# A change to a kernel

A Trainium2 kernel in raw Bass. Each change is traced through the code before it is run; then its result is given, and at the end why.

## The inputs

From the reference program:

~~~python
D_MODEL = 2048
BATCH = 1
SEQ = 512
DEPTH = 1
HEAD_DIM = 64
ATTN_GROUPS = ((128, 1), (512, 4), (2048, 16))
N_ATTN_GROUPS = len(ATTN_GROUPS)
ATTN_HEADS_PER_GROUP = 8
ATTN_HEADS = N_ATTN_GROUPS * ATTN_HEADS_PER_GROUP
ATTN_WIDTH = ATTN_HEADS * HEAD_DIM
ATTN_OUT_WIDTH = ATTN_HEADS_PER_GROUP * HEAD_DIM
ALIBI_MAX_BIAS = 8.0
RWKV_HEADS = 16
RWKV_WIDTH = RWKV_HEADS * HEAD_DIM
DECAY_LORA = 64
ICLR_LORA = 64
GATE_LORA = 160
N_DIRS = 2
N_BRANCHES = 2
RWKV_IN_WIDTH = 3 * RWKV_WIDTH + DECAY_LORA + ICLR_LORA + GATE_LORA
IN_WIDTH = 3 * ATTN_WIDTH + RWKV_IN_WIDTH + N_BRANCHES * D_MODEL
FFN_HIDDEN = -(-8 * D_MODEL // (3 * 256)) * 256
RMS_EPS = 1e-6
GN_EPS = 64e-5
L2_EPS = 1e-12
NEG_INF = -1e30
kernel_name = 'hybrid_dilated_attn_rwkv7_swiglu'
_drawn_inputs = setup_inputs
def setup_inputs(seed: int = 0) -> dict:
    key = jax.random.key(seed)
    ks = jax.random.split(key, 26)
    f32 = jnp.float32
    def nrm(k, shape, scale):
        return jax.random.normal(k, shape, f32) * scale
    L, C = DEPTH, RWKV_WIDTH
    ramp = jnp.linspace(-6.0, -1.0, C, dtype=f32)
    return {
        'x': nrm(ks[0], (BATCH, SEQ, D_MODEL), 1.0),
        'norm1_w': 1.0 + nrm(ks[1], (L, D_MODEL), 0.05),
        'w_in': nrm(ks[2], (L, D_MODEL, IN_WIDTH), D_MODEL ** -0.5),
        'b_gate': nrm(ks[3], (L, N_BRANCHES, D_MODEL), 0.1),
        'q_norm_w': 1.0 + nrm(ks[4], (L, HEAD_DIM), 0.05),
        'k_norm_w': 1.0 + nrm(ks[5], (L, HEAD_DIM), 0.05),
        'shift_mu_prev': jax.random.uniform(ks[6], (L, RWKV_IN_WIDTH), f32, 0.0, 0.5),
        'shift_mu_next': jax.random.uniform(ks[7], (L, RWKV_IN_WIDTH), f32, 0.0, 0.5),
        'decay_w0': ramp + nrm(ks[8], (L, N_DIRS, C), 0.1),
        'decay_w2': nrm(ks[9], (L, N_DIRS, DECAY_LORA, C), 0.5 * DECAY_LORA ** -0.5),
        'iclr_a0': nrm(ks[10], (L, N_DIRS, C), 0.1),
        'iclr_a2': nrm(ks[11], (L, N_DIRS, ICLR_LORA, C), 0.5 * ICLR_LORA ** -0.5),
        'gate_g2': nrm(ks[12], (L, GATE_LORA, C), GATE_LORA ** -0.5),
        'k_k': 0.85 + nrm(ks[13], (L, C), 0.05),
        'k_a': 1.0 + nrm(ks[14], (L, C), 0.05),
        'r_k': nrm(ks[15], (L, RWKV_HEADS, HEAD_DIM), 0.1),
        'ln_x_w': 1.0 + nrm(ks[16], (L, C), 0.05),
        'ln_x_b': nrm(ks[17], (L, C), 0.02),
        'w_branch_attn': nrm(ks[18], (L, ATTN_OUT_WIDTH, D_MODEL), ATTN_OUT_WIDTH ** -0.5),
        'w_branch_rwkv': nrm(ks[19], (L, C, D_MODEL), C ** -0.5),
        'w_out': nrm(ks[20], (L, D_MODEL, D_MODEL), D_MODEL ** -0.5),
        'norm2_w': 1.0 + nrm(ks[21], (L, D_MODEL), 0.05),
        'w_ffn_gate': nrm(ks[22], (L, D_MODEL, FFN_HIDDEN), D_MODEL ** -0.5),
        'w_ffn_up': nrm(ks[23], (L, D_MODEL, FFN_HIDDEN), D_MODEL ** -0.5),
        'w_ffn_down': nrm(ks[24], (L, FFN_HIDDEN, D_MODEL), FFN_HIDDEN ** -0.5),
    }
def setup_inputs(seed=0):
    import zlib
    import numpy as np
    out = dict(_drawn_inputs(seed))
    spreads = {}
    factors = {'b_gate': 4.112,
     'q_norm_w': 8.0,
     'k_norm_w': 8.0,
     'decay_w2': 4.689,
     'iclr_a0': 4.052,
     'k_k': 4.098,
     'k_a': 2.991,
     'ln_x_w': 3.573,
     'ln_x_b': 8.0}
    for name, (base, spread) in spreads.items():
        noise = np.random.default_rng([zlib.crc32(name.encode()), seed]).standard_normal(out[name].shape)
        drawn = base * np.exp(spread * noise) if base else spread * noise
        out[name] = __import__('jax').numpy.asarray(drawn.astype(out[name].dtype))
    for name, factor in factors.items():
        out[name] = (out[name] * factor).astype(out[name].dtype)
    return out
~~~

## The kernel

This version passes the check below. Parts that the changes do not touch are left out, as marked.

~~~python
from contextlib import ExitStack
import numpy as np
import concourse.bass as bass
from concourse import mybir
F32 = mybir.dt.float32
F32R = mybir.dt.float32r
ALU = mybir.AluOpType
ACT = mybir.ActivationFunctionType
AX = mybir.AxisListType
P = 128
SEQ, D_MODEL = 512, 2048
TT = SEQ // P
KD = D_MODEL // P
# ... lines 14 to 23 left out
KF = FFN // P
# ... lines 25 to 51 left out
def two_faced(nc, ctx, name, shape):
    with nc.sbuf_tensor(name + "_rounded", shape, F32R) as rounded:
        pass
    return rounded, ctx.enter_context(nc.sbuf_tensor(name + "_plain", shape, F32))
def weight_stream(nc, ctx, g, tag=""):
# ... lines 57 to 59 left out
    g.w_landed = [nc.alloc_semaphore(f"w_landed{s}{tag}") for s in range(2)]
    g.w_hi_ready = nc.alloc_semaphore(f"w_hi_ready{tag}")
    g.w_lo_ready = nc.alloc_semaphore(f"w_lo_ready{tag}")
    g.w_used = nc.alloc_semaphore(f"w_used{tag}")
    g.out_ready = nc.alloc_semaphore(f"out_ready{tag}")
    g.out_stored = [nc.alloc_semaphore(f"out_stored{s}{tag}") for s in range(2)]
class Step:
    def __init__(self, c, it=0, per=0, outer=0, outer_per=0, loads=0):
        self.c, self.it, self.per, self.outer, self.outer_per = c, it, per, outer, outer_per
        self.slot, self.loads = c % 2, loads
    def count(self, back=0):
        return self.outer * self.outer_per + self.it * self.per + (self.c - back + 1)
    def slot_count(self, back=0):
        return (self.outer * (8 * self.outer_per) + self.it * (8 * self.per)
                + 16 * ((self.c - back) // 2 + 1 + self.loads))
def load_slab(sp, g, n, parts):
    if n.c >= 2:
        sp.wait_ge(g.w_lo_ready, n.count(2))
    at = 0
    for i, (k, view) in enumerate(parts):
        ins = sp.dma_start(g.w_raw[n.slot][:, at:at + k, :], view)
        ins.then_inc(g.w_landed[n.slot], 16)
        at += k
def split_hi(act, g, n, k, dmas=None):
    act.wait_ge(g.w_landed[n.slot], n.slot_count() if dmas is None else dmas)
    if n.c >= 2:
        act.wait_ge(g.w_used, n.count(2))
    act.copy(g.w_hi[n.slot][:, 0:k, :], g.w_raw[n.slot][:, 0:k, :]).then_inc(g.w_hi_ready, 1)
def split_lo(pool, g, n, k):
    pool.wait_ge(g.w_hi_ready, n.count())
    if n.c >= 2:
        pool.wait_ge(g.w_used, n.count(2))
    pool.tensor_tensor(g.w_lo[n.slot][:, 0:k, :], g.w_raw[n.slot][:, 0:k, :],
                       g.w_hi[n.slot][:, 0:k, :].bitcast(F32), ALU.subtract).then_inc(g.w_lo_ready, 1)
def products(pe, g, n, ks, bank, hi, lo, start=True, stop=True):
# ... lines 95 to 104 left out
def phase_setup(nc, g, a, xt):
    with ExitStack() as ctx:
        sb = lambda n, s, d=F32: ctx.enter_context(nc.sbuf_tensor(n, s, d))
        ps = lambda n, s: ctx.enter_context(nc.psum_tensor(n, s, F32))
# ... lines 109 to 153 left out
        with nc.Block() as block:
# ... lines 155 to 227 left out
            def _(dve):
# ... lines 229 to 231 left out
                dve.tensor_scalar(ms[:, :], ssq[:, :], 1.0 / D_MODEL, RMS_EPS, ALU.mult, ALU.add).then_inc(ms_ready, 1)
# ... lines 233 to 240 left out
                dve.tensor_tensor(param(g, "c_self", 0, 27), param(g, "mu_prev", 0, 27), param(g, "mu_next", 0, 27),
                                  ALU.add).then_inc(par_ready, 1)
                dve.wait_ge(par_ready, 3)
                dve.tensor_scalar(param(g, "c_self", 0, 27), param(g, "c_self", 0, 27), -1.0, 1.0, ALU.mult,
                                  ALU.add).then_inc(par_ready, 1)
# ... lines 246 to 255 left out
                for k in range(KD):
# ... lines 257 to 259 left out
                    dve.tensor_tensor(g.h_lo[:, k, :], h_f32[:, k % 2, :], g.h_hi[:, k, :].bitcast(F32),
                                      ALU.subtract).then_inc(hl_ready, 1)
def phase_project(nc, g, a, zt):
# ... lines 263 to 274 left out
    with ExitStack() as ctx:
        sb = lambda n, s, d=F32: ctx.enter_context(nc.sbuf_tensor(n, s, d))
        ps = lambda n, s: ctx.enter_context(nc.psum_tensor(n, s, F32))
        sem = nc.alloc_semaphore
        bank = [ps(f"bank{i}", [P, SEQ]) for i in range(2)]
# ... lines 280 to 286 left out
        s_sb, y, t_sb = (sb(n, [P, SEQ]) for n in ("n_s", "n_y", "n_t"))
# ... lines 288 to 311 left out
        with nc.Block() as block:
            @block.sync
            def _(sp):
# ... lines 315 to 326 left out
                def bonus_loads(row, so_far):
                    sp.wait_ge(b_ready, so_far)
                    for k, first in enumerate((ROW_RKV, ROW_RKV + RW, ROW_RKV + 2 * RW, ROW_IC, ROW_IC + RW)):
                        sp.dma_start(b_in[:, k, :], zt[bass.ds(row + first, P), :]).then_inc(b_landed, 16)
                def bonus_store(row, count):
                    sp.wait_ge(b_ready, count)
                    sp.dma_start(zt[bass.ds(row + ROW_BONUS, P), :], bonus[:, :]).then_inc(b_stored, 16)
                def turn(base, i, row0, freed, counted, ahead, kk=False, norms=0, pair=None):
                    def store(j):
                        st = Step(base + j, i, UN)
                        sp.wait_ge(freed, st.count() - counted)
                        sp.dma_start(zt[bass.ds(i * (UN * P) + (row0 + j * P), P), :],
                                     out[st.slot][:, :]).then_inc(g.out_stored[st.slot], 16)
                        if kk:
                            sp.wait_ge(normed, i * UN + (norms - 24 + j + 1))
                            sp.dma_start(zt[bass.ds(i * (UN * P) + (ROW_KK + (norms - 24 + j) * P), P), :],
# ... lines 343 to 354 left out
                def section(base, n, col0, row0, freed, counted, then, kk=False, norms=0, pairs=False):
                    with sp.Fori(0, n // UN - 1) as i:
                        turn(base, i, row0, freed, counted,
                             [w_in[:, :, bass.ds(i * (UN * P) + (col0 + (j + 3) * P), P)] for j in range(UN)], kk, norms, 0 if pairs else None)
# ... lines 359 to 374 left out
            def _(act):
                split_hi(act, g, Step(2), KD)
# ... lines 377 to 380 left out
                for c in range(2):
                    split_hi(act, g, Step(SA0 + c), KD)
# ... lines 383 to 392 left out
                for base, n, kind, _, _, norms, w, _ in SECTIONS:
                    with act.Fori(0, n // UN) as i:
                        def square(j):
                            st = Step(base + j, i, UN)
                            if w == "k_k":
                                act.wait_ge(g.out_ready, st.count() - C0)
                                act.activation(sq[j % 2][:, :], out[st.slot][:, :], ACT.Square,
                                               scale=g.params[:, bass.ds(i * UN + (PARAMS["k_k"][0] + j), 1)]).then_inc(sq_ready, 1)
                            else:
                                act.wait_ge(drained, st.count() - C0)
# ... lines 403 to 406 left out
                        for j in range(UN):
                            if w:
                                square(j)
                            split_hi(act, g, Step(base + j + 2, i, UN), KD)
# ... lines 411 to 414 left out
                def mix(st, row_tile):
                    act.wait_ge(g.w_used, st.count())
                    act.wait_ge(g.out_stored[st.slot], st.slot_count(2) - 16 * (C0 // 2 + (0 if st.slot else 1)))
                    act.activation(out[st.slot][:, :], bank[st.slot][:, :], ACT.Sigmoid, bias=row_tile).then_inc(mix_ready, 1)
                with act.Fori(0, ND // UN - 1) as i:
                    for j in range(UN):
                        mix(Step(SD0 + j, i, UN), g.params[:, bass.ds(i * UN + (PARAMS["b_gate"][0] + j), 1)])
                        split_hi(act, g, Step(SD0 + j + 2, i, UN), KD)
                for j in range(ND - UN, ND):
                    mix(Step(SD0 + j), param(g, "b_gate", j))
                    if j + 2 < ND:
                        split_hi(act, g, Step(SD0 + j + 2), KD)
            @block.gpsimd
            def _(pool):
                split_lo(pool, g, Step(2), KD)
                with pool.Fori(0, (SD0 - C0) // UN) as i:
                    for j in range(UN):
                        split_lo(pool, g, Step(C0 + j, i, UN), KD)
                with pool.Fori(0, ND // UN) as i:
                    for j in range(UN):
                        split_lo(pool, g, Step(SD0 + j, i, UN), KD)
                        if j == 2:
                            pool.wait_ge(b_landed, i * 80 + 80)
                            pool.tensor_tensor(b_in[:, 3, :], b_in[:, 3, :], b_in[:, 4, :], ALU.add).then_inc(ic_sum, 1)
            @block.tensor
            def _(pe):
                for c in range(C0):
# ... lines 442 to 444 left out
                    products(pe, g, Step(c), [(k, k) for k in range(KD)], bank[c % 2][:, :], g.h_hi, g.h_lo).then_inc(g.w_used, 1)
# ... lines 446 to 458 left out
                def one(st, freed, base):
                    pe.wait_ge(g.w_lo_ready, st.count())
                    if freed is not None:
                        pe.wait_ge(freed, st.count(2) - base)
                    products(pe, g, st, [(k, k) for k in range(KD)], bank[st.slot][:, :], g.h_hi, g.h_lo).then_inc(g.w_used, 1)
# ... lines 464 to 468 left out
                def slabs(base, i, w, norms, first=False):
                    for j in range(UN):
                        one(Step(base + j, i, UN), None if first and j < 2 else drained, C0)
# ... lines 472 to 484 left out
                for j in range(UN):
                    one(Step(SD0 + j), *((drained, C0) if j < 2 else (mix_ready, SD0)))
                bonus_sums(0, 0)
                with pe.Fori(0, ND // UN - 1) as i:
                    for j in range(UN):
                        one(Step(SD0 + UN + j, i, UN), mix_ready, SD0)
                    bonus_sums(i, 1)
            @block.vector
            def _(dve):
                def shift(src, dst, ti, rows=P, it=None):
                    def pr(name):
                        if it is None:
                            return param(g, name, ti)[0:rows, :]
                        return g.params[0:rows, bass.ds(it * UN + (PARAMS[name][0] + ti), 1)]
# ... lines 499 to 503 left out
                    dve.scalar_tensor_tensor(out=dst[0:rows, 1:SEQ], in0=src[0:rows, 0:SEQ - 1], scalar=pr("mu_prev"),
                                             in1=dst[0:rows, 1:SEQ], op0=ALU.mult, op1=ALU.add).then_inc(sem_c, 1)
                    dve.wait_ge(sem_c, cnt(2))
                    shifted[0] += 2
                    return dve.scalar_tensor_tensor(out=dst[0:rows, 0:SEQ - 1], in0=src[0:rows, 1:SEQ], scalar=pr("mu_next"),
                                                    in1=dst[0:rows, 0:SEQ - 1], op0=ALU.mult, op1=ALU.add)
                for c, rows in enumerate((P, P, 32)):
                    dve.wait_ge(g.w_used, c + 1)
                    shift(bank[c % 2], lora[:, c, :], 24 + c, rows).then_inc(lora_ready, 1)
                def slot_free(st):
                    dve.wait_ge(g.out_stored[st.slot], st.slot_count(2) - 16 * (C0 // 2 + (0 if st.slot else 1)))
                K = 5
                def drain(st, first):
                    dve.wait_ge(g.w_used, st.count())
                    if not first:
                        dve.wait_ge(g.out_ready, st.count(2) - C0)
                    dve.tensor_copy(raw[st.slot][:, :], bank[st.slot][:, :]).then_inc(drained, 1)
                def norm(base, i, j, norms, w, first):
# ... lines 522 to 530 left out
                    else:
                        dve.tensor_scalar(s_sb[:, :], nbank[j % 2][:, :], 1.0 / HEAD_DIM, RMS_EPS, ALU.mult, ALU.add).then_inc(s_ready, 1)
                    dve.wait_ge(root, i * UN + (norms + j + 1))
                    rsqrt_newton(link, dve, y[:, :], t_sb[:, :], s_sb[:, :])
                    link(dve.tensor_tensor(y[:, :], y[:, :], t_sb[:, :], ALU.mult))
                    if w == "k_k":
                        if not first:
                            dve.wait_ge(kk_stored[st.slot], i * (8 * UN) + 16 * ((norms - 24 + j) // 2))
                        dve.scalar_tensor_tensor(out=kk_out[st.slot][:, :], in0=out[st.slot][:, :],
                                                 scalar=g.params[:, bass.ds(i * UN + (PARAMS["k_k"][0] + (norms - 24) + j), 1)],
# ... lines 541 to 546 left out
                def turn(base, i, kind, norms, w, tile, first=False):
                    for j in range(UN):
                        st = Step(base + j, i, UN)
                        drain(st, first and j < 2)
                        if kind != "norm":
# ... lines 552 to 556 left out
                            dve.wait_ge(drained, st.count() - C0)
# ... lines 558 to 575 left out
                with dve.Fori(0, NPAIR) as i:
                    def par(name):
                        return g.params[:, bass.ds(i + PARAMS[name][0], 1)]
                    dve.wait_ge(ic_sum, i + 1)
                    dve.tensor_scalar(b_t[:, :], b_in[:, 3, :], -2.0, par("k_a"), ALU.add, ALU.mult).then_inc(b_chain, 1)
                    dve.wait_ge(b_chain, i * 2 + 1)
                    dve.scalar_tensor_tensor(out=b_t[:, :], in0=b_t[:, :], scalar=2.0, in1=b_in[:, 1, :],
                                             op0=ALU.add, op1=ALU.mult).then_inc(b_chain, 1)
# ... lines 584 to 590 left out
CH = 64
NCH = SEQ // CH
NQ = 4
# ... lines 594 to 613 left out
def scan_masks(pool, g, made_masks):
    c = [0]
    def count(ins):
        ins.then_inc(made_masks, 1)
        c[0] += 1
    count(pool.memset(g.seg[:, :], 1.0))
    for s in range(2):
        count(pool.memset(g.tri[s][:, :], 1.0))
    count(pool.memset(g.same[:, :, :], 1.0))
    pool.wait_ge(made_masks, c[0])
    sv = g.seg[:, :].rearrange("p (q c) -> p q c", c=CH)
    count(pool.affine_select(out=sv, in_=sv, compare_op=ALU.not_equal, fill=0.0, base=0,
                             pattern=[[0, NQ], [1, CH]], channel_multiplier=0))
    for s in range(2):
        sign = 1 if s == 0 else -1
        for j, op in enumerate((ALU.is_gt, ALU.is_ge)):
            v = g.tri[s][:, j * P:(j + 1) * P]
            count(pool.affine_select(out=v, in_=v, compare_op=op, fill=0.0, base=0,
                                     pattern=[[sign, P]], channel_multiplier=-sign))
    for l in range(LEVELS + 2):
        b = 1 << l
        v = g.same[:, l, :].rearrange("p (n b) -> p n b", b=b)
        count(pool.affine_select(out=v, in_=v, compare_op=ALU.is_ge, fill=0.0, base=0,
                                 pattern=[[-b, P // b], [0, b]], channel_multiplier=1))
    pool.wait_ge(made_masks, c[0])
    for l in range(LEVELS + 2):
        b = 1 << l
        v = g.same[:, l, :].rearrange("p (n b) -> p n b", b=b)
        count(pool.affine_select(out=v, in_=v, compare_op=ALU.is_ge, fill=0.0, base=b - 1,
                                 pattern=[[b, P // b], [0, b]], channel_multiplier=-1))
    pool.wait_ge(made_masks, c[0])
    count(pool.tensor_tensor(g.lvl[:, :, :], g.same[:, 1:LEVELS + 2, :], g.same[:, 0:LEVELS + 1, :], ALU.subtract))
def phase_scan(nc, g, zt, yt):
    with ExitStack() as ctx:
# ... lines 648 to 650 left out
        bank = [[ctx.enter_context(nc.psum_tensor(f"sbank{s}{b}", [P, NQ, P], F32)) for b in range(4)] for s in S2]
# ... lines 652 to 689 left out
        with nc.Block() as block:
            @block.gpsimd
            def _(pool):
# ... lines 693 to 698 left out
                with pool.Fori(0, NCH) as i:
                    for h in H2:
                        it = i * 2 + h
                        for s in S2:
# ... lines 703 to 707 left out
                            pool.tensor_tensor(xt[s][:, :, :], xt[s][:, :, :], eye, ALU.add).then_inc(pool_done[s], 1)
                            pool.tensor_tensor(x[s][:, :, :], x[s][:, :, :], eye, ALU.add).then_inc(pool_done[s], 1)
# ... lines 710 to 717 left out
            def _(sp):
                def load(s, h, at, first=False):
                    rows = lambda base: zt[base + h * (NQ * P):base + (h + 1) * (NQ * P), bass.ds(at, CH)].rearrange("(q p) c -> p q c", p=P)
# ... lines 721 to 729 left out
                def store(s, h, i, at):
                    sp.wait_ge(taken_by["act"][s], i * (2 * N_EV["act"]) + (h * N_EV["act"] + taken("y")[1]))
                    sp.dma_start(yt[s, h * NQ * P:(h + 1) * NQ * P, bass.ds(at, CH)].rearrange("(q p) c -> p q c", p=P),
# ... lines 733 to 752 left out
            def _(act):
                def exponents(i, h):
                    it = i * 2 + h
                    for s in S2:
# ... lines 757 to 760 left out
                        last = CH - 1 if s == 0 else 0
                        act.activation(g_end[s][h][:, :], cum[s][:, :, last], ACT.Exp).then_inc(exp_done[s], 1)
                def stages(i, h, ahead):
                    it = i * 2 + h
                    for name, b, e in SCAN_STAGES:
# ... lines 766 to 769 left out
                        for s in S2:
                            act.wait_ge(pe_done[s], it * N_PE + made(name))
                            src = bank[s][b]
# ... lines 773 to 780 left out
                def turn(i, last):
                    stages(i, 0, (i, 1))
                    stages(i, 1, None if last else (i + 1, 0))
# ... lines 784 to 788 left out
            def _(dve):
# ... lines 790 to 794 left out
                def decays(i, h):
                    it = i * 2 + h
                    for s in S2:
# ... lines 798 to 803 left out
                        dve.scalar_tensor_tensor(out=W(kd[s]), in0=W(ic_in[s][h]), scalar=-1.0, in1=ka,
                                                 op0=ALU.add, op1=ALU.mult).then_inc(prep_chain[s], 1)
                        dve.wait_ge(prep_chain[s], pc(1))
                        dve.tensor_tensor_scan(cum[s][:, :, :].rearrange("p q c -> p (q c)"), seg[:, :],
                                               lw[s][:, :, :].rearrange("p q c -> p (q c)"), 0.0,
                                               ALU.mult, ALU.add).then_inc(prep_chain[s], 1)
                        dve.tensor_tensor(W(b0[s]), W(kk_in[s][h]), W(ic_in[s][h]), ALU.mult).then_inc(prep_chain[s], 1)
                        dve.wait_ge(prep_chain[s], pc(3))
                        if s == 0:
                            dve.tensor_tensor(W(ex[s]), W(cum[s]), W(lw[s]), ALU.subtract).then_inc(exp_in[s], 1)
                        else:
                            total = cum[s][:, :, CH - 1:CH].broadcast_to([P, NQ, CH])
                            dve.tensor_tensor(W(ex[s]), total, W(cum[s]), ALU.subtract).then_inc(prep_chain[s], 1)
                            dve.wait_ge(prep_chain[s], pc(5))
                            dve.tensor_tensor(W(cum[s]), W(ex[s]), W(lw[s]), ALU.add).then_inc(exp_in[s], 1)
                        dve.scalar_tensor_tensor(out=W(kd[s]), in0=W(kd[s]), scalar=1.0, in1=W(k_in[s][h]),
                                                 op0=ALU.add, op1=ALU.mult).then_inc(prep_chain[s], 1)
                def operands(i, h):
                    it = i * 2 + h
                    for s in S2:
# ... lines 824 to 826 left out
                        for e in range(2):
# ... lines 828 to 833 left out
                            ins = dve.tensor_tensor(kb[r, :, c], kd[s][r], e_inv[s][r], ALU.mult)
                        ins.then_inc(prep_ready[s], 1)
                def stages(i, h, ahead):
                    it = i * 2 + h
                    for name, b, e in SCAN_STAGES:
# ... lines 839 to 844 left out
                        for s in S2:
                            src = bank[s][b]
# ... lines 847 to 854 left out
                            elif name[0] == "u":
                                dve.wait_ge(pool_done[s], it * (N_POOL + 2) + 4)
                                dve.tensor_tensor(xt[s][:, :, :], xt[s][:, :, :], src[:, :, :], ALU.add).then_inc(taken_by["dve"][s], 1)
                            elif name == "m":
                                wait_taken(dve, s, it, "w")
                                dve.tensor_tensor(w2[s][:, :, :], w_sb[s][:, :, :], src[:, :, :], ALU.add).then_inc(taken_by["dve"][s], 1)
                            elif name == "sa":
                                dve.tensor_copy(sa[s][:, :, :], src[:, :, :]).then_inc(taken_by["dve"][s], 1)
                            else:
                                st = state[s][h]
                                dve.tensor_tensor(tn[s][:, :, :], st[:, :, :], src[:, :, :], ALU.add).then_inc(tn_added[s], 1)
# ... lines 866 to 868 left out
                def turn(i, last):
                    stages(i, 0, (i, 1))
                    stages(i, 1, None if last else (i + 1, 0))
# ... lines 872 to 877 left out
            def _(pe):
                with pe.Fori(0, NCH) as i:
                    for h in H2:
# ... lines 881 to 884 left out
                        for name, b, _ in SCAN_STAGES:
                            for s in S2:
                                ar, bb, kb, vb, st = ar_bd[s][h], b_bd[s][h], k_bd[s][h], v_bd[s][h], state[s][h]
                                o = bank[s][b]
# ... lines 889 to 948 left out
def rsqrt_newton(eng_wait, dve, y, t, s):
# ... lines 950 to 952 left out
    eng_wait(dve.tensor_scalar(t, t, -0.5, 1.5, ALU.mult, ALU.add))
def windows(t):
    return min(max(P * t - 64, 0), SEQ - 2 * P)
def phase_attention(nc, g, zt):
# ... lines 957 to 959 left out
    with ExitStack() as ctx:
# ... lines 961 to 992 left out
        with nc.Block() as block:
# ... lines 994 to 1027 left out
            def _(sp):
                with sp.Fori(0, NP) as j:
                    sp.wait_ge(sc_done, j * NU)
                    for gr in range(3):
                        for dst, base in ((q_sb, 0), (k_sb, ATTN_WIDTH), (v_sb, 2 * ATTN_WIDTH)):
                            row = j * P + (ROW_ATTN + base + gr * ATTN_HPG * HEAD_DIM)
                            sp.dma_start(dst[gr][:, :], zt[bass.ds(row, P), :]).then_inc(landed, 16)
# ... lines 1035 to 1113 left out
            def _(dve):
# ... lines 1115 to 1119 left out
                with dve.Fori(0, NP) as j:
                    def soft(u):
# ... lines 1122 to 1125 left out
                        sl = slope[:, gr, bass.ds(j * 2 + e, 1)]
                        parts = ([(0, 1, 0), (1, 3, 1), (3, 4, 2)] if gr == 0 else [(0, 4, 2 + gr)])
                        for a0, a1, dj in parts:
                            ins = dve.scalar_tensor_tensor(out=s_sb[u % 2][:, a0:a1, 0:nk],
                                                           in0=dist[:, dj:dj + 1, 0:nk].broadcast_to([P, a1 - a0, nk]), scalar=sl,
                                                           in1=sc_ps[u % 2][:, a0:a1, 0:nk], op0=ALU.mult, op1=ALU.add)
                        ins.then_inc(biased, 1)
                        dve.wait_ge(biased, j * NU + (u + 1))
                        m = mx_all[gr][:, bass.ds(j * 2 + e, 1), :]
# ... lines 1135 to 1137 left out
                    def file(u):
                        gr, e = U[u]
                        dve.wait_ge(exp_done, j * NU + (u + 1))
                        dve.tensor_copy(dn_all[gr][:, bass.ds(j * 2 + e, 1), :].rearrange("p a t -> p (a t)"), den[u % 2][:, :]).then_inc(den_c, 1)
                        dve.wait_ge(pv_done, j * NU + (u + 1))
                        r = slice(64 * e, 64 * e + 64)
                        o = u_all[gr][r, bass.ds(j, 1), :].rearrange("p a n -> p (a n)")
# ... lines 1145 to 1156 left out
def phase_combine(nc, ctx, g, mx_all, dn_all, u_all, sel, sc_ps, pt_ps, pv_ps, vt_ps):
# ... lines 1158 to 1175 left out
    with nc.Block() as block:
# ... lines 1177 to 1201 left out
        def _(pool):
            for j in range(H // 2):
                pool.wait_ge(oh_ready, j + 1)
                pool.tensor_tensor(g.oa_lo[:, j, :], oa_f[:, j, :], g.oa_hi[:, j, :].bitcast(F32), ALU.subtract).then_inc(ol_ready, 1)
        @block.vector
        def _(dve):
# ... lines 1208 to 1221 left out
            for gr in range(3):
                dve.tensor_tensor(m_row[gr][:, :], m_row[gr][:, :], m_top[:, :], ALU.subtract).then_inc(m_sub, 1)
# ... lines 1224 to 1226 left out
            link(dve.tensor_tensor(total[:, :], d_row[0][:, :], d_row[1][:, :], ALU.add))
            link(dve.tensor_tensor(total[:, :], total[:, :], d_row[2][:, :], ALU.add))
# ... lines 1229 to 1239 left out
            for j in range(H // 2):
                dve.tensor_tensor(u_all[0][:, j, :], u_all[0][:, j, :], u_all[1][:, j, :], ALU.add).then_inc(rows_ready, 1)
                dve.wait_ge(rows_ready, 6 + j + 1)
                dve.tensor_tensor(oa_f[:, j, :], u_all[0][:, j, :], u_all[2][:, j, :], ALU.add).then_inc(o_ready, 1)
def phase_output(nc, g, a, zt, yt, xt, out):
# ... lines 1245 to 1251 left out
    NBLK = 4
    HB = KF // NBLK
    SB, SO, SF = KD, 2 * KD, 3 * KD
    PER = 2 * HB + KD
    with ExitStack() as ctx:
        sem = nc.alloc_semaphore
        bank = [ctx.enter_context(nc.psum_tensor(f"f_bank{i}", [P, SEQ], F32)) for i in range(8)]
        hid, plain = two_faced(nc, ctx, "hid", [P, 2 * HB, SEQ])
        hid_hi, hid_lo = hid[:, 0:HB, :], hid[:, HB:2 * HB, :]
# ... lines 1261 to 1270 left out
        sq_sum, s_sb, y, t_sb = (g.after_oa[:, i, :] for i in range(4))
        sq = [g.after_oa[:, 4 + i, :] for i in range(2)]
        h2f = [g.after_oa[:, 6 + i, :] for i in range(2)]
        sig, act_f = sq
        x2 = g.x2
        act_hi, act_lo = g.act_hi, g.act_lo
        (merged_ready, mhi_ready, mlo_ready, part_ready, gated, mix_used, x2_ready, sq_ready, sq_added, sq_summed, s_ready, root, chain,
         h2_ready, h2hi_ready, h2lo_ready, sig_ready, gs_ready, hid_ready, hhi_ready, hlo_ready, turned, staged) = (sem("f_" + n) for n in (
             "merged_ready", "mhi_ready", "mlo_ready", "part_ready", "gated", "mix_used", "x2_ready", "sq_ready", "sq_added", "sq_summed",
             "s_ready", "root", "chain", "h2_ready", "h2hi_ready", "h2lo_ready", "sig_ready", "gs_ready", "hid_ready",
             "hhi_ready", "hlo_ready", "turned", "staged"))
# ... lines 1282 to 1294 left out
        def gate_up(b, i, j):
            return Step(SF + j, i, 2, b, PER)
        def down(b, i, j):
            return Step(SF + 2 * HB + j, i, 2, b, PER)
        def one(v):
            return v.rearrange("p a n -> p (a n)")
        with nc.Block() as block:
            @block.sync
            def _(sp):
                def mix_load(j, br, m):
                    sp.dma_start(mix[j], zt[bass.ds(m * P + (ROW_MIX + br * D_MODEL), P), :]).then_inc(mix_landed[j], 16)
# ... lines 1306 to 1321 left out
                with sp.Fori(0, KD // 2) as i:
                    for j in range(2):
                        load_slab(sp, g, branch(i, j), [(KB, w_b[:, :, bass.ds(i * (2 * P) + j * P, P)])])
# ... lines 1325 to 1328 left out
                with sp.Fori(0, KD // 2) as i:
                    for j in range(2):
                        load_slab(sp, g, outp(i, j), [(KD, w_o[:, :, bass.ds(i * (2 * P) + j * P, P)])])
                    sp.wait_ge(x2_ready, i * 2)
                    for j in range(2):
                        sp.dma_start(xin[j], xt[bass.ds(i * (2 * P) + j * P, P), :]).then_inc(xin_landed[j], 16)
                with sp.Fori(0, NBLK) as b:
                    with sp.Fori(0, HB) as i:
                        for j, w in enumerate((w_g, w_u)):
                            load_slab(sp, g, gate_up(b, i, j), [(KD, w[:, :, bass.ds(b * (HB * P) + i * P, P)])])
                    with sp.Fori(0, KD // 2) as i:
                        for j in range(2):
                            load_slab(sp, g, down(b, i, j), [(HB, w_d[:, bass.ds(b * HB, HB), bass.ds(i * (2 * P) + j * P, P)])])
# ... lines 1342 to 1347 left out
            def _(pe):
                def attn_slab(m):
# ... lines 1350 to 1352 left out
                    products(pe, g, Step(m), [(k, k) for k in range(KA)], bank[m % 2][:, :], g.oa_hi, g.oa_lo).then_inc(g.w_used, 1)
                for p in range(NP):
# ... lines 1355 to 1357 left out
                    pe.matmul(bank[4 + p % 2][:, :], g.head_ones[:, :], wkv[:, p, :], start=True, stop=True).then_inc(mean_made, 1)
# ... lines 1359 to 1361 left out
                for p in range(NP):
                    pe.wait_ge(gsq_ready, p + 1)
                    ins = pe.matmul(bank[6][0:2 * NP, :], to_heads[:, p, :], gsq[p % 2], start=p == 0, stop=p == NP - 1)
# ... lines 1365 to 1368 left out
                for p in range(NP):
                    if p >= 2:
                        pe.wait_ge(gn_chain, p - 1)
                    pe.matmul(bank[4 + p % 2][:, :], from_heads[:, p, :], gy, start=True, stop=True).then_inc(bc_made, 1)
                    attn_slab(8 + p)
                pe.wait_ge(olo_ready, NP)
                def slabs(step, first, freed, i, K, banks, hi, lo):
                    for j in range(2):
                        st = step(i, first + j)
                        pe.wait_ge(g.w_lo_ready, st.count())
                        if first:
                            pe.wait_ge(freed, i * 2 + (j + 1))
                        products(pe, g, st, [(k, k) for k in range(K)], bank[banks + j][:, :], hi, lo).then_inc(g.w_used, 1)
# ... lines 1382 to 1386 left out
                with pe.Fori(0, KD // 2 - 1) as i:
                    slabs(outp, 2, x2_ready, i, KD, 4, act_hi, act_lo)
                pe.wait_ge(sq_added, KD)
                pe.matmul(bank[2][:, :], g.all_ones[:, :], sq_sum, start=True, stop=True).then_inc(sq_summed, 1)
                pe.wait_ge(h2lo_ready, KD)
                with pe.Fori(0, NBLK) as b:
                    with pe.Fori(0, HB) as i:
                        for j in range(2):
                            st = gate_up(b, i, j)
                            pe.wait_ge(g.w_lo_ready, st.count())
                            pe.wait_ge(hid_ready if j else gs_ready, b * HB + i)
                            products(pe, g, st, [(k, k) for k in range(KD)], bank[6 + j][:, :], act_hi, act_lo).then_inc(g.w_used, 1)
                    with pe.Fori(0, KD // 2) as i:
                        for j in range(2):
                            st = down(b, i, j)
                            pe.wait_ge(g.w_lo_ready, st.count())
                            pe.wait_ge(hlo_ready, b * HB + HB)
                            pe.wait_ge(x2_ready, b * KD + i * 2 + (KD + j - 1))
                            products(pe, g, st, [(k, k) for k in range(HB)], bank[j][:, :], hid_hi, hid_lo).then_inc(g.w_used, 1)
                for n in range(KD):
                    t, q = n % TT, n // TT
                    pe.wait_ge(x2_ready, KD + (NBLK - 1) * KD + 4 * q + 4)
                    if n >= 2:
                        pe.wait_ge(staged, n - 1)
                    for m in range(4):
                        ins = pe.transpose(bank[2 + n % 2][:, m * P:(m + 1) * P], x2[:, 4 * q + m, t * P:(t + 1) * P], g.ident[:, :])
                    ins.then_inc(turned, 1)
            @block.scalar
            def _(act):
                for m in range(2):
                    split_hi(act, g, Step(m), KA)
                for p in range(NP):
# ... lines 1419 to 1422 left out
                    if p < 2:
                        split_hi(act, g, Step(2 + p), KA)
                for m in range(4, 6):
                    split_hi(act, g, Step(m), KA)
                act.wait_ge(gs_done, 1)
                act.activation(gy, gs, ACT.Sqrt).then_inc(groot, 1)
                for m in range(6, 10):
                    split_hi(act, g, Step(m), KA)
                for p in range(NP):
                    act.wait_ge(go_ready, p + 1)
                    act.copy(g.or_hi[:, p, :], go[p % 2]).then_inc(ohi_ready, 1)
                    split_hi(act, g, Step(10 + p), KA if 10 + p < SB else KB)
                def high_merged(m, j):
                    act.wait_ge(merged_ready, m + 1)
                    act.copy(one(act_hi[:, bass.ds(m, 1), :]), merged[j]).then_inc(mhi_ready, 1)
                with act.Fori(0, KD // 2 - 1) as i:
                    for j in range(2):
                        split_hi(act, g, branch(i, j + 2), KB)
                        high_merged(i * 2 + j, j)
                for j in range(2):
                    split_hi(act, g, outp(0, j), KD)
                    high_merged(KD - 2 + j, j)
                with act.Fori(0, KD // 2 - 1) as i:
                    for j in range(2):
                        split_hi(act, g, outp(i, j + 2), KD)
                        act.wait_ge(x2_ready, i * 2 + (j + 1))
                        act.wait_ge(sq_added, i * 2)
                        act.activation(sq[j], one(x2[:, bass.ds(i * 2 + j, 1), :]), ACT.Square).then_inc(sq_ready, 1)
                for j in range(2):
                    act.wait_ge(x2_ready, KD - 1 + j)
                    act.wait_ge(sq_added, KD - 2)
                    act.activation(sq[j], x2[:, KD - 2 + j, :], ACT.Square).then_inc(sq_ready, 1)
                    split_hi(act, g, gate_up(0, 0, j), KD)
                act.wait_ge(s_ready, 1)
                act.activation(y, s_sb, ACT.Sqrt).then_inc(root, 1)
                for k in range(KD):
                    act.wait_ge(h2_ready, k + 1)
                    act.copy(act_hi[:, k, :], h2f[k % 2]).then_inc(h2hi_ready, 1)
                def block_of_hidden(b, last):
                    def sigmoid(i):
                        act.wait_ge(g.w_used, gate_up(b, i, 0).count())
                        act.wait_ge(gs_ready, b * HB + i)
                        act.activation(sig, bank[6][:, :], ACT.Sigmoid).then_inc(sig_ready, 1)
                    def high_hidden(i):
                        act.wait_ge(hid_ready, b * HB + (i + 1))
                        act.copy(one(hid_hi[:, bass.ds(i, 1), :]), act_f).then_inc(hhi_ready, 1)
                    with act.Fori(0, HB - 1) as i:
                        sigmoid(i)
                        for j in range(2):
# ... lines 1472 to 1480 stand in the diff
                    if not last:
                        for j in range(2):
                            split_hi(act, g, gate_up(b, 0, PER + j), KD)
                with act.Fori(0, NBLK - 1) as b:
                    block_of_hidden(b, False)
                block_of_hidden(NBLK - 1, True)
            @block.gpsimd
            def _(pool):
                for v in (to_heads, from_heads):
                    pool.memset(v, 1.0).then_inc(sel_ready, 1)
                pool.wait_ge(sel_ready, 2)
                views = ((to_heads, [[2 * HEAD_DIM, NP], [-HEAD_DIM, 2 * NP]], 1),
                         (from_heads, [[2 * HEAD_DIM, NP], [1, P]], -HEAD_DIM))
                for v, pat, chan in views:
                    pool.affine_select(out=v, in_=v, compare_op=ALU.is_ge, fill=0.0, base=0, pattern=pat,
                                       channel_multiplier=chan).then_inc(sel_ready, 1)
                pool.wait_ge(sel_ready, 4)
                for v, pat, chan in views:
                    pool.affine_select(out=v, in_=v, compare_op=ALU.is_ge, fill=0.0, base=HEAD_DIM - 1,
                                       pattern=[[-st, n] for st, n in pat], channel_multiplier=-chan).then_inc(sel_ready, 1)
                for m in range(10):
                    split_lo(pool, g, Step(m), KA)
                for p in range(NP):
                    pool.wait_ge(ohi_ready, p + 1)
                    pool.tensor_tensor(g.or_lo[:, p, :], go[p % 2], g.or_hi[:, p, :].bitcast(F32), ALU.subtract).then_inc(olo_ready, 1)
                    split_lo(pool, g, Step(10 + p), KA if 10 + p < SB else KB)
                def low_merged(m, j):
                    pool.wait_ge(mhi_ready, m + 1)
                    pool.tensor_tensor(one(act_lo[:, bass.ds(m, 1), :]), merged[j], one(act_hi[:, bass.ds(m, 1), :].bitcast(F32)),
                                       ALU.subtract).then_inc(mlo_ready, 1)
                with pool.Fori(0, KD // 2 - 1) as i:
                    for j in range(2):
                        split_lo(pool, g, branch(i, j + 2), KB)
                        low_merged(i * 2 + j, j)
                for j in range(2):
                    low_merged(KD - 2 + j, j)
                    split_lo(pool, g, outp(0, j), KD)
# ... lines 1518 to 1530 stand in the diff
                    dve.wait_ge(g.w_used, m + 1)
                    dve.wait_ge(mix_landed[m % 2], 16 * (m // 2 + 1))
                    dve.tensor_tensor(part[:, m, :], mix[m % 2], bank[m % 2][:, :], ALU.mult).then_inc(part_done, 1)
                for p in range(NP):
                    if p % 2 == 0:
                        dve.wait_ge(y_landed[p // 2], 32)
                    dve.tensor_tensor(wkv[:, p, :], wkv[:, p, :], y_back[:, p, :], ALU.add).then_inc(w_ready, 1)
                for p in range(NP):
                    dve.wait_ge(mean_made, p + 1)
                    dve.scalar_tensor_tensor(out=wkv[:, p, :], in0=bank[4 + p % 2][:, :], scalar=-1.0 / HEAD_DIM, in1=wkv[:, p, :],
                                             op0=ALU.mult, op1=ALU.add).then_inc(d_ready, 1)
                for m in range(4):
                    gate_attn(m)
                dve.wait_ge(var_made, NP)
                dve.tensor_scalar(gs, bank[6][0:2 * NP, :], 1.0 / HEAD_DIM, GN_EPS, ALU.mult, ALU.add).then_inc(gs_done, 1)
                glinks = [0]
                def glink(ins):
                    ins.then_inc(gchain, 1)
                    glinks[0] += 1
                    dve.wait_ge(gchain, glinks[0])
                dve.wait_ge(groot, 1)
# ... lines 1552 to 1556 left out
                for p in range(NP):
                    dve.wait_ge(bc_made, p + 1)
                    dve.scalar_tensor_tensor(out=wkv[:, p, :], in0=wkv[:, p, :], scalar=param(g, "lnw", p), in1=bank[4 + p % 2][:, :],
                                             op0=ALU.mult, op1=ALU.mult).then_inc(gn_chain, 1)
                    dve.wait_ge(gn_chain, p + 1)
                    dve.scalar_tensor_tensor(out=wkv[:, p, :], in0=wkv[:, p, :], scalar=param(g, "lnb", p), in1=bonus[:, p, :],
                                             op0=ALU.add, op1=ALU.add).then_inc(gchain, 1)
# ... lines 1564 to 1569 left out
                with dve.Fori(0, KD // 2) as i:
                    for j in range(2):
                        dve.wait_ge(g.w_used, branch(i, j).count())
                        dve.wait_ge(mix_landed[j], i * 16 + (16 * (KD // 2) + 16))
                        dve.tensor_tensor(mix[j], mix[j], bank[2 + j][:, :], ALU.mult).then_inc(part_ready, 1)
                        dve.wait_ge(part_ready, i * 2 + (j + 1))
                        dve.wait_ge(mlo_ready, i * 2)
                        dve.tensor_tensor(merged[j], one(part[:, bass.ds(i * 2 + j, 1), :]), mix[j], ALU.add).then_inc(merged_ready, 1)
                dve.memset(sq_sum, 0.0).then_inc(chain, 1)
                dve.wait_ge(chain, 1)
                with dve.Fori(0, KD // 2) as i:
                    for j in range(2):
                        dve.wait_ge(g.w_used, outp(i, j).count())
                        dve.wait_ge(xin_landed[j], i * 16 + 16)
                        dve.tensor_tensor(one(x2[:, bass.ds(i * 2 + j, 1), :]), bank[4 + j][:, :], xin[j], ALU.add).then_inc(x2_ready, 1)
                        dve.wait_ge(sq_ready, i * 2 + (j + 1))
                        dve.wait_ge(sq_added, i * 2 + j)
                        dve.tensor_tensor(sq_sum, sq_sum, sq[j], ALU.add).then_inc(sq_added, 1)
                links = [1]
                def link(ins):
                    ins.then_inc(chain, 1)
                    links[0] += 1
                    dve.wait_ge(chain, links[0])
                dve.wait_ge(sq_summed, 1)
                dve.tensor_scalar(s_sb, bank[2][:, :], 1.0 / D_MODEL, RMS_EPS, ALU.mult, ALU.add).then_inc(s_ready, 1)
                dve.wait_ge(root, 1)
                rsqrt_newton(link, dve, y, t_sb, s_sb)
                link(dve.tensor_tensor(y, y, t_sb, ALU.mult))
                def normed(k):
                    if k >= 2:
                        dve.wait_ge(h2lo_ready, k - 1)
                    dve.scalar_tensor_tensor(out=h2f[k % 2], in0=x2[:, k, :], scalar=param(g, "norm2", k), in1=y,
                                             op0=ALU.mult, op1=ALU.mult).then_inc(h2_ready, 1)
                normed(0)
                for k in range(KD):
                    if k + 1 < KD:
# ... lines 1606 to 1626 stand in the diff
def build(nc, a, out):
    g = Shared()
    with ExitStack() as ctx:
        zt = nc.dram_tensor("zt", [ROW_END, SEQ], F32, kind="Internal").ap()
        yt = nc.dram_tensor("yt", [2, RW, SEQ], F32, kind="Internal").ap()
        xt = nc.dram_tensor("xt", [D_MODEL, SEQ], F32, kind="Internal").ap()
        sb = lambda n, s, d=F32: ctx.enter_context(nc.sbuf_tensor(n, s, d))
        g.ident = sb("ident", [P, P])
        g.head_ones = sb("head_ones", [P, P])
        g.all_ones = sb("all_ones", [P, P])
        g.params = sb("params", [P, N_PARAM])
        with nc.cleanup_on_exit(), ExitStack() as c1:
            weight_stream(nc, c1, g)
            g.h_hi = c1.enter_context(nc.sbuf_tensor("h_hi", [P, KD, SEQ], F32R))
            g.h_lo = c1.enter_context(nc.sbuf_tensor("h_lo", [P, KD, SEQ], F32R))
            phase_setup(nc, g, a, xt)
            phase_project(nc, g, a, zt)
        n_oa = ATTN_HPG * HEAD_DIM // P
        oa, g.after_oa = two_faced(nc, ctx, "oa", [P, 2 * n_oa, SEQ])
        g.oa_hi, g.oa_lo = oa[:, 0:n_oa, :], oa[:, n_oa:2 * n_oa, :]
        with ExitStack() as c2:
            g.seg, g.same, g.lvl = (c2.enter_context(nc.sbuf_tensor(n, shape, F32)) for n, shape in (
# ... lines 1649 to 1654 left out
        orw, g.x2 = two_faced(nc, ctx, "orw", [P, KD, SEQ])
# ... lines 1656 to 1678 left out
~~~

## The check

Each version is built for the chip and then run in the instruction-level simulator with its race detector on. The run must end, and the outputs must be finite and agree with the reference within bounds. A version can fail by a data race, a semaphore race, a deadlock, NaN or inf, wrong values, a read of memory that it has not written, or a refusal by the build. The simulator fills memory that was never written with NaN and refuses most reads of bytes that still belong to an earlier tile.

## Change 1, to the kernel above

~~~diff
--- before.py
+++ after.py
@@ -1472,9 +1472,9 @@
                             split_hi(act, g, gate_up(b, i, j + 2), KD)
                         high_hidden(i)
                     sigmoid(HB - 1)
-                    for j in range(2):
-                        split_hi(act, g, down(b, 0, j), HB)
+                    split_hi(act, g, down(b, 0, 0), HB)
                     high_hidden(HB - 1)
+                    split_hi(act, g, down(b, 0, 1), HB)
                     with act.Fori(0, KD // 2 - 1) as i:
                         for j in range(2):
                             split_hi(act, g, down(b, i, j + 2), HB)
@@ -1518,13 +1518,8 @@
                 with pool.Fori(0, KD // 2 - 1) as i:
                     for j in range(2):
                         split_lo(pool, g, outp(i, j + 2), KD)
-                with pool.Fori(0, NBLK) as b:
-                    with pool.Fori(0, HB) as i:
-                        for j in range(2):
-                            split_lo(pool, g, gate_up(b, i, j), KD)
-                    with pool.Fori(0, KD // 2) as i:
-                        for j in range(2):
-                            split_lo(pool, g, down(b, i, j), HB)
+                for j in range(2):
+                    split_lo(pool, g, gate_up(0, 0, j), KD)
             @block.vector
             def _(dve):
                 def gate_attn(m):
@@ -1606,21 +1601,41 @@
                         normed(k + 1)
                     dve.wait_ge(h2hi_ready, k + 1)
                     dve.tensor_tensor(act_lo[:, k, :], h2f[k % 2], act_hi[:, k, :].bitcast(F32), ALU.subtract).then_inc(h2lo_ready, 1)
-                with dve.Fori(0, NBLK) as b:
-                    with dve.Fori(0, HB) as i:
-                        dve.wait_ge(sig_ready, b * HB + i + 1)
-                        dve.tensor_tensor(t_sb, sig, bank[6][:, :], ALU.mult).then_inc(gs_ready, 1)
-                        dve.wait_ge(g.w_used, gate_up(b, i, 1).count())
-                        dve.wait_ge(gs_ready, b * HB + i + 1)
-                        dve.tensor_tensor(act_f, t_sb, bank[7][:, :], ALU.mult).then_inc(hid_ready, 1)
-                        dve.wait_ge(hhi_ready, b * HB + i + 1)
-                        dve.tensor_tensor(one(hid_lo[:, bass.ds(i, 1), :]), act_f, one(hid_hi[:, bass.ds(i, 1), :].bitcast(F32)),
-                                          ALU.subtract).then_inc(hlo_ready, 1)
-                    with dve.Fori(0, KD // 2) as i:
+                def gated_hidden(b, i):
+                    dve.wait_ge(sig_ready, b * HB + i + 1)
+                    dve.tensor_tensor(t_sb, sig, bank[6][:, :], ALU.mult).then_inc(gs_ready, 1)
+                def hidden(b, i):
+                    dve.wait_ge(g.w_used, gate_up(b, i, 1).count())
+                    dve.wait_ge(gs_ready, b * HB + i + 1)
+                    dve.tensor_tensor(act_f, t_sb, bank[7][:, :], ALU.mult).then_inc(hid_ready, 1)
+                    dve.wait_ge(hhi_ready, b * HB + i + 1)
+                    dve.tensor_tensor(one(hid_lo[:, bass.ds(i, 1), :]), act_f, one(hid_hi[:, bass.ds(i, 1), :].bitcast(F32)),
+                                      ALU.subtract).then_inc(hlo_ready, 1)
+                def added(b, i, j):
+                    dve.wait_ge(g.w_used, down(b, i, j).count())
+                    x = one(x2[:, bass.ds(i * 2 + j, 1), :])
+                    dve.tensor_tensor(x, x, bank[j][:, :], ALU.add).then_inc(x2_ready, 1)
+                def block_of_hidden(b, last):
+                    with dve.Fori(0, HB - 1) as i:
+                        gated_hidden(b, i)
+                        split_lo(dve, g, gate_up(b, i, 2), KD)
+                        hidden(b, i)
+                        split_lo(dve, g, gate_up(b, i, 3), KD)
+                    gated_hidden(b, HB - 1)
+                    split_lo(dve, g, down(b, 0, 0), HB)
+                    hidden(b, HB - 1)
+                    split_lo(dve, g, down(b, 0, 1), HB)
+                    with dve.Fori(0, KD // 2 - 1) as i:
                         for j in range(2):
-                            dve.wait_ge(g.w_used, down(b, i, j).count())
-                            x = one(x2[:, bass.ds(i * 2 + j, 1), :])
-                            dve.tensor_tensor(x, x, bank[j][:, :], ALU.add).then_inc(x2_ready, 1)
+                            added(b, i, j)
+                            split_lo(dve, g, down(b, i, j + 2), HB)
+                    for j in range(2):
+                        added(b, KD // 2 - 1, j)
+                        if not last:
+                            split_lo(dve, g, gate_up(b, 0, PER + j), KD)
+                with dve.Fori(0, NBLK - 1) as b:
+                    block_of_hidden(b, False)
+                block_of_hidden(NBLK - 1, True)
                 for n in range(KD):
                     dve.wait_ge(turned, n + 1)
                     dve.tensor_copy(plain[:, n, :], bank[2 + n % 2][:, :]).then_inc(staged, 1)
~~~

### Trace

1. The hunks, in order.
 - Hunk 1 (scalar queue): the split of `down(b, 0, 1)` moves from before `high_hidden(HB - 1)` to after it. It touches `w_hi`, `w_raw`, `w_hi_ready`, `hhi_ready`.
 - Hunk 2 (gpsimd queue): the `NBLK` loop of `split_lo` is removed and two calls remain, `split_lo(pool, g, gate_up(0, 0, j), KD)`. It touches `w_lo`, `w_lo_ready`.
 - Hunk 3 (vector queue): the FFN loop is split into `gated_hidden`, `hidden`, `added`. All later `split_lo` calls are placed between them on `dve`, and the last block is peeled.

2. Constants. FFN is 5632, so `KF` is 44, `HB = 11`, `KD = 16`, `PER = 2*11+16 = 38`, `SF = 48`. Slab 48 is `gate_up(0,0,0)`, with count 49 and slot 0. Slab 49 is `gate_up(0,0,1)`, count 50, slot 1. Slab 50 has count 51 and slot 0. `down(0,0,0)` is slab 70, and block 1 begins at 86, which equals `gate_up(0,0,PER)`.

3. Is every slab from 48 on given exactly one low part? Pool makes 48 and 49. Trips i = 0..9 of the `HB - 1` loop on `dve` make 50 to 69. The two calls after it make 70 and 71. Trips i = 0..6 of the `KD // 2 - 1` loop make 72 to 85. The `not last` calls make 86 and 87. In block 1, trip 0 begins at 88. The last block makes no 200 or 201, and nothing loads them, since SP's loops end at slab 48 + 4*38 - 1 = 199. The set is complete.

4. Are the operands legal on the vector engine? `split_lo(dve, ...)` runs a `tensor_tensor` over two SBUF inputs, both full 128-partition tensors beginning at partition 0, into the F32R tensor `w_lo`. The vector engine already writes F32R `act_lo` with the same operation in a printed line. No PSUM or new tensor is involved, so no space changes.

5. Can the new order hang at the first trip? DVE does `gated_hidden(0,0)`, which waits `sig_ready` 1. Scalar's `sigmoid(0)` waits `w_used` 49. Scalar then runs `split_hi` of 50 and 51. Slab 50 loads once `w_lo_ready` is 49 and is split once `w_used` is 49. Slab 51 loads once `w_lo_ready` is 50 and is split once `w_used` is 50; PE's slab 49 waits only for `w_lo_ready` 50 and `hid_ready` 0. So both high parts come. DVE makes low 50, then `hidden` waits `w_used` 50, raises `hid_ready`, and scalar's `high_hidden(0)` answers. Low 51 follows. No cycle.

6. The turn at i = HB-1 = 10. Scalar runs `sigmoid(10)`, high 70, `high_hidden(10)`, high 71. DVE runs `gated_hidden(10)`, low 70, `hidden(10)`, low 71. Slab 70 loads after low 68 and slab 71 after low 69, both made in trip 9. High 71 waits `w_used` 70, PE's slab 69, which needs low 69 and `hid_ready` 10, from trip 9. PE's slab 70 needs low 70 and `hlo_ready` 11. The chain advances.

7. Down trips: `added(b, 0, 0)` waits `w_used` 71, then low 72 waits high 72, which waits the same `w_used`. PE's slab 72 waits `x2_ready` at 0 + 2 + 16 - 1 = 17, which is one `added` beyond the earlier 16. That is bank 0 drained. At the end, `added(0, 7, 0)` precedes low 86, whose high waits `w_used` 85, slab 84. Closed, and the deadlock question closes with it.

8. Buffer reuse within DVE's own slabs: does the `w_raw` reload wait for the low part? `load_slab` waits `w_lo_ready, n.count(2)`, and once one engine makes all increments that count names one particular slab. `split_lo` waits `w_used` of the slab two before, so PE is finished with that `w_lo` slot. Closed from slab 52 on.

9. The handover itself: `w_lo_ready` now has two producers, Pool up to count 50 and DVE from 51. Is Pool's increment for 49 ordered before DVE's increment for 50? What DVE's low 50 waits for:
 - `w_hi_ready` 51, raised by scalar after `w_landed` of slab 50 and `w_used` 49.
 - `w_used` 49, raised by PE's slab 48, which waits `w_lo_ready` 49, Pool's low 48 only.
 - The load of slab 50, which waits `w_lo_ready` 49, the same increment.
 - `sig_ready` 1, which again needs only `w_used` 49.

10. Could an earlier wait carry the order? Scalar made high 49 before `s_ready`, but it waits on no Pool result for it. DVE's norm steps wait `h2hi_ready`, from scalar. PE waits `h2lo_ready`, now from DVE. SP waits 50 only for slab 51, whose load is behind slab 50's and which low 50 does not need. PE's wait for 50 belongs to slab 49, after `w_used` 49 has already been raised. None of these leads from Pool's low 49 to DVE's low 50.

11. Followed to the failure: suppose Pool is still in low 49 with `w_lo_ready` at 49. PE finishes slab 48, scalar makes high 50, DVE makes low 50 and raises the semaphore to 50. PE's `pe.wait_ge(g.w_lo_ready, st.count())` for slab 49 is then met by DVE's increment, and PE reads `w_lo[1]` while Pool writes it. SP's wait for slab 51 at 50 can also be met, and the DMA would overwrite `w_raw[1]` under Pool's read. The Trainium skill's overview says engines run in parallel and synchronize only through semaphores, so the long norm stretch between gives likelihood and no order.

12. The removed Pool loop had been the sole producer, so its program order had closed this. On the likely timing Pool finishes low 49 during the sixteen norm steps, so values would come out right. The fault is one of ordering, present on every schedule as an absent dependency, and the check has a race detector.

13. Weighing: no hang, no illegal operand, no missing slab. The remaining fault is the count 50 of `w_lo_ready`, reachable by Pool's or DVE's increment. The semaphore race would be met before the data races on `w_lo[1]` and `w_raw[1]` that follow from it. The forecast is a semaphore race; the doubt is whether the detector judges by order or by the observed run.

Verdict before the run: it fails with a semaphore race (chance of passing: 24 in 100).

### Result

The version failed with a semaphore race.

~~~text
SemaphoreRace: DVE (I-10244) increments semaphore 103:w_lo_ready_b from 50 to 51 and is not ordered after SP (I-8282)'s wait for it >= 50, which can be met by Pool (I-9901) (incremented it to 50) and also by this update: on hardware the wait may pass after either.
~~~

## Trying a fix

Step 9 found this fault, and step 11 names SP's wait. Pool (I-9901) makes 50 for slab 49. DVE (I-10244) makes 51 for slab 50. SP (I-8282) waits for 50 to reload slab 51. One repair is to order DVE's first low part after Pool's last increment.

~~~diff
--- before.py
+++ after.py
@@ -1634,4 +1634,5 @@
                         if not last:
                             split_lo(dve, g, gate_up(b, 0, PER + j), KD)
+                dve.wait_ge(g.w_lo_ready, gate_up(0, 0, 1).count())
                 with dve.Fori(0, NBLK - 1) as b:
                     block_of_hidden(b, False)
~~~

The new wait is for 50, and before DVE's first low part only Pool can supply it. Every DVE increment then follows the increments counted by the waits for 49 and 50, which makes them safe. Pool's low 49 needs high 49 and slab 47's use, neither of which waits for the FFN loop on DVE, so no cycle forms. The remaining risk is another race in the reordered vector queue, hidden by the first; steps 5 to 8 hold and make it small. Chance of passing: 90 in 100.

The patched version passed the check.

The run confirms that a wait for 50 before the loop removes the race and brings no hang; it was not run on a chip. The patch cures the fault and keeps every hunk of the change. It gives up an overlap: `gated_hidden(0, 0)`, which needs only `sig_ready` 1, now also waits for Pool's low 49. The same wait directly before `split_lo(dve, g, gate_up(b, i, 2), KD)` would leave it free, at the price of repeating on every trip (not run).

## Why change 1 failed

An increment that a wait for at least a count did not count is safe when it is ordered after the wait, or after the updates that the wait counted. Here it was ordered after neither. The rule is that of the message. Before the change Pool made every low part, so its queue order supplied this.

Values on a chip could come out wrong if Pool lagged (not run): the engines synchronize only through semaphores, per the Trainium skill's overview.

The trace in hindsight. Steps 9 to 11 decided it, and they hold: they listed what low 50 waits for, found no path from Pool's low 49, and named the wait in the message. Step 11 took a schedule where DVE makes 50; the run had Pool make 50 and DVE 51, which agrees with step 12's likely timing. Recounted: `HB` 11, `PER` 38, slabs 48 to 199, and `x2_ready` 17 for slab 72. The result settles step 13's doubt: the detector judges by order, since the observed increments came in the harmless order. The data races on `w_lo[1]` and `w_raw[1]` named in step 11 were not reported, and the patched version rules them out, since its wait orders Pool's low 49 first. Its pass also bears out steps 5 to 8 on hangs and buffer reuse. The "now" in step 10 is wrong: DVE raised `h2lo_ready` before the change too, and the argument does not rest on that word. No deciding step rested on left-out lines.

To carry over. When later increments of a counting semaphore move to another engine, check the handover. For each wait meant for one of the old engine's increments, the new engine's first increment must be ordered after that wait, or after the increments that the wait counts.
